# A change to a kernel

A Trainium2 kernel in raw Bass. Each change is traced through the code before it is run; then its result is given, and at the end why.

## The inputs

From the reference program:

~~~python
D_MODEL = 1024
BATCH = 1
SEQ = 256
DEPTH = 2
GRID_W = 64
CTX_LEN = 256
EPS = 1e-6
POOL_WIDTH = 512
POOL_WINDOWS = (2, 4, 8, 16)
POOL_GROUP = POOL_WIDTH // len(POOL_WINDOWS)
HY_WIDTH = 512
HY_EMB = 33
HY_BANDS = (HY_EMB - 1) // 2
HY_FILTER_HIDDEN = 64
MLA_HEADS = 8
QK_NOPE = 64
QK_ROPE = 32
QK_DIM = QK_NOPE + QK_ROPE
V_HEAD = 64
Q_LORA = 384
KV_LORA = 256
MLA_SCALE = QK_DIM ** -0.5
ROPE_BASE = 10000.0
Q_BLOCK = 128
D_FF = 4 * D_MODEL
N_BRANCH = 3
N_MOD = 6
OFF_POOL = 0
OFF_HY = OFF_POOL + POOL_WIDTH
OFF_Q = OFF_HY + 3 * HY_WIDTH
OFF_KV = OFF_Q + Q_LORA
OFF_GATE = OFF_KV + KV_LORA + QK_ROPE
D_IN = OFF_GATE + N_BRANCH * D_MODEL
kernel_name = 'hybrid_pool_hyena_mla_prefix_dit'
~~~

The reference program's inputs, by name, type and shape:

~~~text
x: float32 [1, 256, 1024]
c: float32 [1, 1024]
ctx: float32 [1, 256, 1024]
c_ctx: float32 [1024]
w_mod: float32 [2, 1024, 6144]
b_mod: float32 [2, 6144]
norm1_g: float32 [2, 1024]
norm2_g: float32 [2, 1024]
w_in: float32 [2, 1024, 5792]
pool_w: float32 [2, 4, 128, 128]
pool_scale: float32 [2, 512]
pool_out: float32 [2, 512, 1024]
hy_conv_w: float32 [2, 3, 1536]
hy_conv_b: float32 [2, 1536]
hy_f_w1: float32 [2, 33, 64]
hy_f_b1: float32 [2, 64]
hy_f_freq1: float32 [2, 64]
hy_f_w2: float32 [2, 64, 64]
hy_f_b2: float32 [2, 64]
hy_f_freq2: float32 [2, 64]
hy_f_w3: float32 [2, 64, 1024]
hy_decay: float32 [2, 2, 512]
hy_bias: float32 [2, 512]
hy_out: float32 [2, 512, 1024]
q_norm_g: float32 [2, 384]
w_uq: float32 [2, 384, 768]
kv_norm_g: float32 [2, 256]
w_ukv: float32 [2, 256, 1024]
w_o: float32 [2, 512, 1024]
w_out: float32 [2, 1024, 1024]
w_ff1: float32 [2, 1024, 4096]
w_ff2: float32 [2, 4096, 1024]
final_g: float32 [1024]
~~~

## The kernel

This version passes the check below. Parts that the changes do not touch are left out, as marked.

~~~python
import numpy as np
import concourse.bass as bass
from concourse import mybir
from contextlib import ExitStack
D = 1024
KB = D // 128
GATE_PARTS = {"c0": 0, "c1": 4, "a0": 0, "a1": 2, "a2": 4, "b0": 0, "b1": 3, "b2": 6}
B_PARTS = ("b0", "b1", "b2")
SEQ = 256
CTX = 256
T = SEQ + CTX
DEPTH = 2
EPS = 1e-6
POOL_WINDOWS = (2, 4, 8, 16)
HY = 512
HYB = HY // 128
# ... lines 17 to 19 left out
NOPE = 64
ROPE = 32
QK = NOPE + ROPE
VH = 64
QL = 384
QB = QL // 128
KVL = 256
# ... lines 27 to 30 left out
OFF_HY = 512
OFF_Q = OFF_HY + 3 * HY
OFF_KV = OFF_Q + QL
OFF_GATE = OFF_KV + KVL + ROPE
VECTORS = 6
GROUPS = DEPTH * VECTORS
SLOTS = 4
AHEAD = 3
MOD_FIRST = 2 * KB
PAIR_SLOTS = 4
WAVE = 4
WAVE_BANKS = (2, 3, 0, 1)
MOD_SLOTS = 2
MOD_COLS = D // 4
PAD = 8
NFREQ = 2 * SEQ // 2
SHIFT = 48
ROOM = 64
def _phases():
    out = []
# ... lines 51 to 57 stand in the diff
            ("uq", "MMM"), ("ukv", "MM"), ("gate_c1", "MMMM"),
            ("wo", with_mods("MMmmMMmm")),
            ("pool", with_mods("MMmmMMmm")),
            ("gate_a0", with_mods("MMmm")), ("gate_a1", with_mods("MMmm")), ("pool_w", "M"),
# ... lines 62 to 70 stand in the diff
BANKS_OF = {"wo": 2, "pool_out": 2, "hy_out": 2, "ff2a": 0.5, "ff2b": 0.5, "uq": 2, "ukv": 4, "pool_w": 4}
class Phase:
    def __init__(self, layer, name, pattern, g0, act0, dve0, part0):
        self.layer, self.name = layer, name
        self.g0, self.act0, self.dve0, self.part0 = g0, act0, dve0, part0
        self.per_unit = max(1, BANKS_OF.get(name, 1))
        self.mains = pattern.count("M")
# ... lines 78 to 86 stand in the diff
        j = -1
        for kind in pattern:
            if kind == "M":
                j += 1
                order.append(("main", p.g0 + j))
# ... lines 92 to 102 stand in the diff
        if name in BY_ACT:
            act += p.results
        else:
# ... lines 106 to 111 stand in the diff
    for kind, i in order:
        if kind == "main":
# ... lines 114 to 126 stand in the diff
_COLS, _AT = {}, 0
for _name, _n in [("c", 2 * KB), ("gain", 4 * KB * 2), ("final_g", KB), ("pool_scale", DEPTH * 4),
                  ("conv_w", DEPTH * 3 * 3 * HYB), ("conv_b", DEPTH * 3 * HYB), ("hy_bias", DEPTH * HYB),
                  ("q_g", DEPTH * QB), ("kv_g", DEPTH * KVB), ("b_mod", GROUPS * KB * 2),
                  ("f_b", 2), ("f_freq", 2), ("neg_t", 2), ("not_first", 2), ("eps", 1)]:
    _COLS[_name] = (_AT, _n)
# ... lines 133 to 143 left out
def backbone(nc, x_in, units_in, pairs_in, mod_units_in, params_in, consts_in, fwd_in, inv_in, counts_in, emb_in, f_w12_in,
# ... lines 145 to 147 left out
    ctx = ExitStack()
    with ctx:
        def alloc(scope, name, shape, dt=F):
            return scope.enter_context(nc.sbuf_tensor(name, [128, *shape], dt))
        def by_layer(scope, name, blocks, shifts):
            room = alloc(scope, name, (blocks * T + ROOM,), R)
            return [room[:, at:at + blocks * T].rearrange("p (k t) -> p k t", t=T) for at in shifts]
        def sem(name):
            return ctx.enter_context(nc.semaphore(name))
        def sems(name, n=DEPTH):
            return [sem(f"{name}_{i}") for i in range(n)]
# ... lines 159 to 169 left out
        mods = alloc(ctx, "mods", (GROUPS, KB, 2))
        mod_rows = alloc(ctx, "mod_rows", (MOD_COLS,))
        mod_ring = alloc(ctx, "mod_ring", (MOD_SLOTS, 1024))
# ... lines 173 to 176 left out
        f_rl1 = alloc(ctx, "f_rl1", (DEPTH, HYB))
        f_bias = alloc(ctx, "f_bias", (DEPTH, HYB))
        def param(name, *shape):
            at, n = _COLS[name]
            v = params[:, at:at + n]
# ... lines 182 to 189 left out
        conv_w = param("conv_w", DEPTH, 3, 3 * HYB)
        conv_b = param("conv_b", DEPTH, 3 * HYB)
        hy_bias = param("hy_bias", DEPTH, HYB)
        q_g = param("q_g", DEPTH, QB)
        kv_g = param("kv_g", DEPTH, KVB)
        b_mod = param("b_mod", GROUPS, KB, 2)
# ... lines 196 to 201 left out
        KBYTE = 256
        alloc(ctx, "pad", (32,))
        with ExitStack() as s:
            lat_sq = alloc(s, "lat_sq", (QB + KVB, T))
            alloc(s, "pad_a1", (6 * KBYTE,))
# ... lines 207 to 222 left out
            f_even = [alloc(s, "f_even", (2, HY)), mod_ring[:, 0, :].rearrange("p (a b) -> p a b", b=HY)]
            f_odd = [alloc(s, "f_odd", (2, HY)), mod_ring[:, 1, :].rearrange("p (a b) -> p a b", b=HY)]
            filt0 = alloc(s, "filt0", (FILT,))
            decay = alloc(s, "decay", (2 * HY,))
        with ExitStack() as s:
            pairs_0 = alloc(s, "pairs_0", (2, KB, 256))
            alloc(s, "pad_p", (16 * KBYTE,))
            pairs_1 = alloc(s, "pairs_1", (KB, 256))
        pair_slots = [pairs_0[:, 0, :, :], pairs_0[:, 1, :, :], pairs_1[:, :, :],
                      mod_ring[:, :, :].rearrange("p a b -> p (a b)").rearrange("p (k c) -> p k c", c=256)]
        with ExitStack() as s:
            alloc(s, "pad_n", (16 * KBYTE,))
            normed = alloc(s, "normed", (KB, T))
        with ExitStack() as s:
            alloc(s, "pad_r", (40 * KBYTE,))
            q_pe = alloc(s, "q_pe", (2, T))
            k_pe = alloc(s, "k_pe", (T,))
        with ExitStack() as s:
# ... lines 241 to 251 left out
        with ExitStack() as s:
            alloc(s, "pad_c", (16 * KBYTE,))
            y = alloc(s, "y", (KB, T))
            alloc(s, "pad_d", (16 * KBYTE + 2 * ROOM,))
# ... lines 256 to 261 left out
        with ExitStack() as s:
            alloc(s, "pad_e", (32 * KBYTE,))
            z_t = alloc(s, "z_t", (T // 128, HY))
            alloc(s, "pad_f", (4 * KBYTE + 2 * ROOM,))
            spec_tmp = alloc(s, "spec_tmp", (2, HY))
            x0 = alloc(s, "x0", (HYB, T))
            z = alloc(s, "z", (HYB, T))
# ... lines 269 to 272 left out
            conv_v = sq[:, 0, :]
            mixh_of, mixl_of = ([v.rearrange("p a b -> p (a b)").rearrange("p (s c t) -> p s c t", s=2, t=SEQ) for v in at]
                                for at in (fh_of, fl_of))
            mix = sq[:, :, :].rearrange("p a b -> p (a b)").rearrange("p (c t) -> p c t", t=SEQ)
        with ExitStack() as s:
            hid_h_of = by_layer(s, "hid_h", 16, (0, SHIFT))
# ... lines 279 to 284 stand in the diff
        params_in_s, consts_in_s, h_in_s = sem("params_loaded"), sem("consts_loaded"), sems("h_loaded", 4)
        sine_in_s, f_w3_in_s, ftab_in_s = sem("sine_inputs_loaded"), sem("f_w3_loaded"), sem("ftab_loaded")
        decay_in_s = sems("decay_loaded")
        unit_loaded = sems("unit_loaded", SLOTS)
        hi_ready, lo_ready = sem("weight_hi_ready"), sem("weight_lo_ready")
        unit_done = sem("unit_multiplied")
        part_done = sem("part_multiplied")
        act_bank_free = sem("act_bank_free")
        dve_bank_free = sem("dve_bank_free")
        pair_loaded = sems("pair_loaded", PAIR_SLOTS)
        pair_done, pair_copied, pair_turned = sem("pair_multiplied"), sem("pair_rows_copied"), sem("pair_rows_turned")
        pair_added, pair_ready = sem("pair_added"), sem("pair_ready")
# ... lines 297 to 302 stand in the diff
        mod_ready = sem("mod_ready")
        silu_sig, silu_clear, silu_ready = (sem(n) for n in ("silu_sig", "silu_clear", "silu_ready"))
        h_squared, squares_added, sumsq_ready = sem("h_squared"), sem("squares_added"), sem("sumsq_ready")
        last_squared = sem("last_block_squared")
        std_ready, rstd_ready = sem("std_ready"), sem("rstd_ready")
        normed_dve, normed_pool = sem("normed_by_vector"), sem("normed_by_gpsimd")
        x_hi, x_split = sem("x_hi_ready"), sem("x_split")
        dve_step = sem("dve_step")
        pool_step = sem("pool_step")
        act_step = sem("act_step")
        f_pre, f_arg_ready, f_sin = sem("f_pre"), sem("f_arg_ready"), sem("f_sin")
        f_env, f_parts, f_abs, f_summed = (sem(n) for n in ("f_env", "f_parts", "f_abs", "f_summed"))
        f_saved = [sems("f_saved_0", 5), sems("f_saved_1", 1) * 5]
        f_taps, f_weighted, f_l1, f_l1_ready = sem("f_taps"), sem("f_weighted"), sem("f_l1"), sem("f_l1_ready")
        f_spec, f_copied = sem("f_spec"), sem("f_copied")
        lat_sq_ready = sems("lat_sq_ready")
        lat_sumsq, lat_std, lat_rstd = sems("lat_sumsq"), sems("lat_std"), sems("lat_rstd")
        kpe_rotated, kpe_ready, kpe_spread = sem("kpe_rotated"), sem("kpe_ready"), sems("kpe_spread")
# ... lines 321 to 327 stand in the diff
        pads_clear, pool_hi = sems("pads_clear"), sems("pool_hi")
        tables_loaded, conv_mid, zv_ready, z_transposed, z_copied = (sems(n) for n in ("tables_loaded", "conv_mid", "zv_ready", "z_transposed", "z_copied"))
        z_spec, z_cross, spec_ready, conv_done, hy_mixed, hy_hi, hy_ready = (sems(n) for n in ("z_spec", "z_cross", "spec_ready", "conv_done", "hy_mixed", "hy_hi", "hy_ready"))
        spec_tmp_ready = sems("spec_tmp_ready")
        relu2_ready, hid_hi, hid_ready = sem("relu2_ready"), sem("hid_hi"), sem("hid_ready")
        out_stored = sem("out_stored")
        def streams(layer):
            return [(0, slice(0, SEQ)), (1, slice(SEQ, T))] if layer == 0 else [(0, slice(0, SEQ))]
        def drained(layer, name, count=None):
# ... lines 337 to 344 stand in the diff
            engine.wait_ge(mod_ready, count - MOD_FIRST // KB)
        def unit_width(g):
            return UNIT_WIDTHS.get(g, 1024)
        def wait_result(engine, p, j, i):
            if i == p.per_unit - 1:
                engine.wait_ge(unit_done, p.g0 + j + 1)
# ... lines 351 to 365 left out
        def await_normed(engine, v, m):
            if v < 2 * DEPTH:
                engine.wait_ge(normed_dve, KB * v + m + 1)
            elif m in BY_POOL:
                engine.wait_ge(normed_pool, BY_POOL.index(m) + 1)
# ... lines 371 to 378 left out
        def _(sp):
            sp.dma_start(params[:, :], params_in).then_inc(params_in_s, 16)
            for c in range(4):
                sp.dma_start(h[:, 2 * c:2 * c + 2, :], x_in[:, 2 * c:2 * c + 2, :]).then_inc(h_in_s[c], 16)
            for kind, i in LOADS:
                if kind == "main":
                    if i >= SLOTS:
                        sp.wait_ge(lo_ready, i - SLOTS + 1)
                    n = unit_width(i)
                    sp.dma_start(raw[:, i % SLOTS, 0:n], units_in[i, :, 0:n]).then_inc(unit_loaded[i % SLOTS], 16)
                elif kind == "pair":
                    if i >= PAIR_SLOTS:
# ... lines 391 to 398 stand in the diff
                    sp.dma_start(buffer, mod_units_in[i - MOD_FIRST]).then_inc(loaded, 16)
            for m in BY_POOL[-1], KB - 2:
                await_normed(sp, 2 * DEPTH, m)
            sp.dma_start(out, h[:, :, 0:SEQ]).then_inc(out_stored, 16)
            sp.wait_ge(out_stored, 16)
        @block.gpsimd
        def _(pool):
# ... lines 406 to 474 left out
            for layer in range(DEPTH):
# ... lines 476 to 482 left out
                pool.wait_ge(o_ready[layer], HEADS // 2 * ns)
# ... lines 484 to 488 left out
                for g, w in enumerate(POOL_WINDOWS):
# ... lines 490 to 499 left out
                    at = PAD - w // 2
                    mean = sums[:, (g + 1) % 2, 0:ns, 0:SEQ]
                    chained(pool.tensor_tensor(mean, src[:, :, at:at + SEQ], counts[:, g, 0:ns, :], ALU.mult))
# ... lines 503 to 518 left out
                add_branch(layer, "hy_out")
                squares(2 * layer + 1, layer, "w_out")
                squares(2 * layer + 2, layer, "ff2b")
# ... lines 522 to 524 left out
        def _(act):
# ... lines 526 to 529 left out
                act.wait_ge(act_step, steps[0])
            def split(g):
                if g >= UNITS:
                    return
                if g >= SLOTS:
                    act.wait_ge(unit_done, g - SLOTS + 1)
                act.wait_ge(unit_loaded[g % SLOTS], 16 * (g // SLOTS + 1))
# ... lines 537 to 545 stand in the diff
            def hi_copy(dst, src, wait, value, signal):
                act.wait_ge(wait, value)
                act.activation(dst, src, ACT.Copy).then_inc(signal, 1)
            def std(v):
                n = NORM_T[v]
                if v:
                    act.wait_ge(dve_bank_free, drained((v - 1) // 2, "w_out" if v % 2 else "ff2b"))
                    act.wait_ge(squares_added, added_before(v + 1))
                    act.activation(sq[:, 1, 0:n], h[:, KB - 1, 0:n], ACT.Square).then_inc(last_squared, 1)
# ... lines 555 to 577 left out
            def gates(layer, b):
                p = PHASES[layer, "gate_" + b]
                n = width(layer)
                m0 = GATE_PARTS[b]
                for j in range(p.mains):
                    split(p.g0 + j + AHEAD)
                    act.wait_ge(unit_done, p.g0 + j + 1)
                    act.activation(sig[:, m0 + j, 0:n], ps[:, (p.act0 + j) % 2, 0:n], ACT.Sigmoid).then_inc(act_bank_free, 1)
                    mod_events(p, j)
            def straight(layer, name):
                p = PHASES[layer, name]
                for j in range(p.mains):
                    split(p.g0 + j + AHEAD)
                    yield j, p
                    mod_events(p, j)
# ... lines 593 to 628 left out
            for g in range(2, WAVE):
                split(g)
            for m in range(KB):
# ... lines 632 to 637 left out
                elif m == 1:
                    filter_envelope(0)
                elif m == 4:
# ... lines 641 to 645 left out
            split(WAVE)
# ... lines 647 to 649 left out
            split(WAVE + 1)
# ... lines 651 to 653 left out
            split(WAVE + 2)
            filter_copy(0, 3)
            split(WAVE + 3)
            lat_square(0, 4, 2 + (PHASES[0, "kv"].dve0 + 1) % 2, 4, T)
            filter_copy(0, 4)
            filter_absolutes(1)
            split(2 * WAVE)
            for i in range(5):
                filter_copy(1, i)
            for layer in range(DEPTH):
                n = width(layer)
                ns = n // SEQ
                if layer:
                    i = 0
                    for name, nt in (("q", n), ("kv", T)):
                        for j, p in straight(layer, name):
                            lat_square(layer, i, 2 + (p.dve0 + j) % 2, p.g0 + j, nt)
# ... lines 671 to 698 left out
                for jb, (hd, s) in enumerate(jobs):
# ... lines 700 to 702 left out
                    if jb >= 3:
                        act.wait_ge(pv_done[layer], (jb - 1) // 2)
                    for half in range(2 if jobs[jb][1] == 0 else 1):
                        act.activation(probs_t[jb % 3][:, 2 * half:2 * half + 2, :],
                                       ps[:, 6 + half, :].rearrange("p (k q) -> p k q", q=SEQ), ACT.Copy).then_inc(pt_act[layer], 1)
                for _ in straight(layer, "wo"):
                    pass
                for j, p in straight(layer, "pool"):
                    act.wait_ge(unit_done, p.g0 + j + 1)
# ... lines 712 to 727 left out
                for j, p in straight(layer, "hy"):
                    third, i = divmod(j, HYB)
                    act.wait_ge(unit_done, p.g0 + j + 1)
# ... lines 731 to 740 left out
                for s, b in enumerate(B_PARTS):
                    gates(layer, b)
                    if s < ns:
                        for c in range(HYB):
                            hi_copy(mixh_of[layer][:, s, c, :], mix[:, c, :], hy_mixed[layer], HYB * s + c + 1, hy_hi[layer])
                def y_hi_copy(m):
                    hi_copy(xh_of[layer][:, m, 0:n], y[:, m, 0:n], y_added[layer], KB + m + 1, y_hi[layer])
                for j, p in straight(layer, "hy_out"):
# ... lines 749 to 753 left out
                for _ in straight(layer, "w_out"):
                    pass
                norm(2 * layer + 1)
                for half in "ab":
# ... lines 758 to 761 left out
                    for j, p in straight(layer, "ff1" + half):
                        act.wait_ge(unit_done, p.g0 + j + 1)
# ... lines 764 to 772 left out
        def _(dve):
# ... lines 774 to 784 left out
            def mod_events(p, j):
                for what, v in p.after[j]:
                    if what == "turn":
                        add_mod(v)
            def add_mod(v):
                dve.wait_ge(mod_turned, v + 1 - MOD_FIRST // KB)
# ... lines 791 to 793 left out
            def loop(layer, name, drain=None):
                p = PHASES[layer, name]
                for j in range(p.mains):
                    split(p.g0 + j + AHEAD)
                    if drain is not None:
                        drain(p, j)
                    mod_events(p, j)
            def straight(layer, name):
                p = PHASES[layer, name]
                first_bank = 0 if name in BY_ACT else 2
                r0 = p.act0 if name in BY_ACT else p.dve0
                for j in range(p.mains):
                    split(p.g0 + j + AHEAD)
# ... lines 807 to 809 left out
                    mod_events(p, j)
# ... lines 811 to 822 left out
            def norm(v):
                shift = VECTORS * (v // 2) + 3 * (v % 2)
                vectors_ready(dve, shift + 2)
# ... lines 826 to 868 left out
            def filter_l1(f):
                dve.wait_ge(f_l1, f + 1)
                src = ps[:, 5, 64 + HYB * f:64 + HYB * (f + 1)]
# ... lines 872 to 894 left out
            for g in range(2, WAVE):
                split(g)
            for m in range(KB):
# ... lines 898 to 904 left out
                elif m >= 2:
# ... lines 906 to 908 left out
            for layer in range(DEPTH):
# ... lines 910 to 916 left out
                if layer == 0:
                    for i in range(WAVE):
                        latent(i, WAVE_BANKS[i])
                        split(WAVE + i)
                    latent(WAVE, 2 + (PHASES[0, "kv"].dve0 + 1) % 2)
                    filter_l1(0)
                    split(2 * WAVE)
                    dve.wait_ge(unit_done, PHASES[0, "kpe"].g0 + 1)
                    dve.tensor_copy(k_pe_raw[0:ROPE, :], ps[0:ROPE, 2 + PHASES[0, "kpe"].dve0 % 2, :]).then_inc(dve_bank_free, 1)
# ... lines 926 to 998 left out
                def outputs(jb):
                    hd, s = jobs[jb]
                    if hd % 2:
                        pair = jb // 2
                        dve.wait_ge(pv_done[layer], pair + 1)
# ... lines 1004 to 1006 left out
                        dve.tensor_tensor(fl_of[layer][:, hd // 2, t], src, fh_of[layer][:, hd // 2, t].bitcast(F), ALU.subtract)\
                           .then_inc(o_ready[layer], 1)
# ... lines 1009 to 1020 left out
                def branch_out(name, b):
                    first = {"c": 0, "a": 0, "b": KB}[b]
                    for j, i, p, bank in straight(layer, name):
                        m = 2 * j + i
                        dve.wait_ge(act_bank_free, gate_drained(layer, b, m))
                        if b != "c" and first + m >= 2:
                            dve.wait_ge(y_added[layer], first + m - 1)
# ... lines 1028 to 1052 left out
                def hy_unit(third, i):
                    p = PHASES[layer, "hy"]
                    j = third * HYB + i
                    split(p.g0 + j + AHEAD)
# ... lines 1057 to 1066 left out
                    mod_events(p, j)
                for third in range(3):
                    for i in range(HYB):
# ... lines 1070 to 1073 left out
                def spectra_product(s):
                    dve.wait_ge(z_spec[layer], 4 * (s + 1))
                    if s:
                        dve.wait_ge(conv_done[layer], HYB * s)
# ... lines 1078 to 1085 left out
                def mixed(s):
                    t = slice(s * SEQ, (s + 1) * SEQ)
                    def lo(c):
                        dve.wait_ge(hy_hi[layer], HYB * s + c + 1)
                        dve.tensor_tensor(mixl_of[layer][:, s, c, :], mix[:, c, :], mixh_of[layer][:, s, c, :].bitcast(F), ALU.subtract).then_inc(hy_ready[layer], 1)
                    if s:
                        dve.wait_ge(hy_ready[layer], HYB * s)
                    for c in range(HYB):
                        dve.wait_ge(conv_done[layer], HYB * s + c // 2 * 2 + 2)
                        chained(dve.scalar_tensor_tensor(mix[:, c, :], z[:, c, t], f_bias[:, layer, c:c + 1],
                                                         ps[:, 2 + c // 2, c % 2 * SEQ:(c % 2 + 1) * SEQ], ALU.mult, ALU.add))
                        dve.scalar_tensor_tensor(mix[:, c, :], mix[:, c, :], f_rl1[:, layer, c:c + 1], x0[:, c, t],
                                                 ALU.mult, ALU.mult).then_inc(hy_mixed[layer], 1)
                        if c:
                            lo(c - 1)
                    lo(HYB - 1)
                for s, b in enumerate(B_PARTS):
# ... lines 1103 to 1107 left out
                branch_out("hy_out", "b")
                def residual(gate):
                    def drain(p, j, m):
                        bank = 2 + (p.dve0 + m) % 2
                        dve.wait_ge(unit_done, p.g0 + j + 1)
# ... lines 1113 to 1125 left out
                vectors_ready(dve, VECTORS * layer + 3)
                loop(layer, "w_out", each_unit(residual(VECTORS * layer + 2)))
                norm(2 * layer + 1)
                for half in "ab":
                    r0 = 16 * (2 * layer + (half == "b"))
                    def square(p, j, r0=r0):
                        dve.wait_ge(hid_ready, r0 + j + 1)
# ... lines 1133 to 1137 left out
                        if j == p.mains - 1:
                            hidden_lo(j)
                    def hidden_lo(i, r0=r0):
                        dve.wait_ge(hid_hi, r0 + i + 1)
                        dve.tensor_tensor(hid_l_of[layer][:, i, 0:n], relu2[:, i % 2, 0:n],
                                          hid_h_of[layer][:, i, 0:n].bitcast(F), ALU.subtract).then_inc(hid_ready, 1)
                    if layer == 0 and half == "a":
                        dve.memset(small[:, 2:3], 0.0).then_inc(hid_ready, 2)
                        dve.memset(small[:, 3:4], 0.0).then_inc(relu2_ready, 2)
                    loop(layer, "ff1" + half, square)
                    vectors_ready(dve, VECTORS * layer + 6)
# ... lines 1149 to 1154 left out
        def _(pe):
            def three(dst, w_h, w_l, m_h, m_l, first, last):
                pe.matmul(dst, w_h, m_h, start=first, stop=False)
                pe.matmul(dst, w_h, m_l, start=False, stop=False)
                return pe.matmul(dst, w_l, m_h, start=False, stop=last)
            def cols(slot, at, n=128):
                return wh[:, slot, at:at + n], wl[:, slot, at:at + n]
            def blocks(dst, slot, mh, ml, n, k0=0, count=KB, first=True, last=True, at=0, ready=None):
                for k in range(count):
                    if ready:
                        pe.wait_ge(ready[0], ready[1] + k + 1)
                    if any(mh is v for v in mixh_of):
# ... lines 1167 to 1169 left out
                    mm = three(dst, *cols(slot, at + 128 * k), *moving, first and k == 0, last and k == count - 1)
                return mm
            def mod_unit(i):
                v, k = divmod(i, KB)
                if k == 0 and v >= 4:
                    vectors_ready(pe, v - 1)
# ... lines 1176 to 1179 left out
                                   buffer[:, j * MOD_COLS:(j + 1) * MOD_COLS], start=k == 0, stop=k == KB - 1)
                mm.then_inc(mod_done, 1)
            def turn_mod(v):
                pe.wait_ge(mod_copied, v + 1 - MOD_FIRST // KB)
                for b in range(2):
                    mm = pe.matmul(ps[:, mod_bank(v), MOD_COLS + 8 * b:MOD_COLS + 8 * b + 8], mod_rows[:, b * 128:(b + 1) * 128],
# ... lines 1186 to 1195 stand in the diff
                if m >= 2:
                    pe.wait_ge(pair_added, m - 1)
                for r in range(2):
                    for j in range(4):
                        mm = pe.matmul(ps[32 * j:32 * j + 32, 4 + m % 2, 0:256], silu_wide[:, 4 * r + j, :],
                                       pair_slots[m % PAIR_SLOTS][:, 4 * r + j, :], start=r == 0, stop=r == 1)
# ... lines 1202 to 1208 left out
            def wave_step(layer, k, units, n, ready):
                pe.wait_ge(ready[0], ready[1] + k + 1)
                for g, bank in units:
# ... lines 1212 to 1216 left out
            def wave(layer, units, n, ready):
                for k in range(KB):
                    wave_step(layer, k, units, n, ready)
            def loop(layer, name, main, j0=0):
                p = PHASES[layer, name]
                for j in range(j0, p.mains):
                    pe.wait_ge(lo_ready, p.g0 + j + 1)
                    main(p, j)
                    mod_events(p, j)
            def straight(layer, name):
                p = PHASES[layer, name]
                for j in range(p.mains):
                    pe.wait_ge(lo_ready, p.g0 + j + 1)
                    yield j, p, (p.g0 + j) % SLOTS
                    mod_events(p, j)
# ... lines 1232 to 1245 left out
            def gates(layer, b):
                n = width(layer)
                def main(p, j):
                    bank = act_bank(p, j)
                    blocks(ps[:, bank, 0:n], (p.g0 + j) % SLOTS, xh_of[layer], xl_of[layer], n).then_inc(unit_done, 1)
                loop(layer, "gate_" + b, main)
# ... lines 1252 to 1260 left out
            def filter_spectrum(f, i):
                part, at = [(f_even[f], 0), (f_even[f], 128), (f_odd[f], 2 * NFREQ), (f_odd[f], NFREQ + 128),
# ... lines 1263 to 1268 left out
                for tb in range(2):
                    mm = pe.matmul(ps[:, 7 - o % 2, :], ftab0[:, tb, at:at + 128], part[:, tb, :], start=tb == 0, stop=tb == 1)
                mm.then_inc(f_spec, 1)
            def filter_l1(f):
# ... lines 1273 to 1275 left out
                for c in range(HYB):
                    mm = pe.matmul(ps[:, 5, 64 + HYB * f + c:65 + HYB * f + c], envelope[:, f, 0, c * 128:(c + 1) * 128], ones[:, 0:1],
# ... lines 1278 to 1282 left out
            def warm(count):
                for _ in range(count):
# ... lines 1285 to 1300 left out
            first = [(g, WAVE_BANKS[g]) for g in range(WAVE)]
            for m in range(KB):
                if m + 1 < KB:
                    turn_pair(m + 1)
                wave_step(0, m, first, T, (x_split, 0))
# ... lines 1306 to 1314 left out
            def first_kv():
                p = PHASES[0, "kv"]
                pe.wait_ge(lo_ready, p.g0 + 2)
                bank = dve_bank(p, 1)
                blocks(ps[:, bank, :], (p.g0 + 1) % SLOTS, xh_of[0], xl_of[0], T).then_inc(unit_done, 1)
            def key_pe(layer):
                for j, p, slot in straight(layer, "kpe"):
                    bank = dve_bank(p, j)
                    for k in range(KB):
                        mm = three(ps[0:ROPE, bank, :], *cols(slot, k * ROPE, ROPE), xh_of[layer][:, k, :], xl_of[layer][:, k, :], k == 0, k == KB - 1)
# ... lines 1325 to 1338 left out
            pe.wait_ge(f_copied, 5 * DEPTH)
            pe.wait_ge(dve_bank_free, drained(0, "kv"))
            for layer in range(DEPTH):
                n = width(layer)
                ns = n // SEQ
                if layer:
                    p = PHASES[layer, "q"]
                    wave(layer, [(p.g0 + j, dve_bank(p, j)) for j in range(2)], n, (x_split, 2 * KB * layer))
                    mod_events(p, 0)
                    pe.wait_ge(lo_ready, p.g0 + 3)
                    bank = dve_bank(p, 2)
                    blocks(ps[:, bank, 0:n], (p.g0 + 2) % SLOTS, xh_of[layer], xl_of[layer], n).then_inc(unit_done, 1)
                    for j, p, slot in straight(layer, "kv"):
# ... lines 1352 to 1358 stand in the diff
                        mm = pe.matmul(ps[:, bank, 0:nt], ones, lat_sq[:, first + k, 0:nt], start=k == 0, stop=k == count - 1)
                    mm.then_inc(lat_sumsq[layer], 1)
                for tb in range(T // 128):
                    for k in range(KVB):
                        mm = pe.matmul(ps[:, 7, tb:tb + 1], lat_sq[:, QB + k, tb * 128:(tb + 1) * 128], ones[:, 0:1],
                                       start=k == 0, stop=k == KVB - 1)
# ... lines 1365 to 1369 left out
                for j, p, slot in straight(layer, "uq"):
                    for i in range(2):
                        bank = dve_bank(p, 2 * j + i)
                        blocks(ps[:, bank, 0:n], slot, cqh, cql, n, count=QB, at=i * QL).then_inc((part_done, unit_done)[i], 1)
# ... lines 1374 to 1379 left out
                for j, p, slot in straight(layer, "ukv"):
                    for i in range(4):
                        bank = dve_bank(p, 4 * j + i)
                        if j == 0:
                            mm = blocks(ps[:, bank, :], slot, ckh, ckl, T, count=KVB, at=i * KVL)
                        else:
                            t = slice(128 * i, 128 * i + 128)
                            for k in range(KVB):
                                w_h, w_l = cols(slot, k * 512, 512)
# ... lines 1389 to 1401 left out
                def transposes(jb):
                    keys = T if jobs[jb][1] == 0 else CTX
                    pe.wait_ge(probs_ready[layer], 2 * jb + 2)
                    if jb:
                        pe.wait_ge(pt_act[layer], copies(jb))
                    for kb in range(keys // 128):
                        for qb in range(2):
                            at = (kb % 2) * SEQ + qb * 128
                            mm = pe.transpose(ps[:, 6 + kb // 2, at:at + 128], probs[:, 2 * (jb % 2) + qb, kb * 128:(kb + 1) * 128], ident)
                    mm.then_inc(transposed[layer], 1)
                def weighted_values(pair):
# ... lines 1413 to 1415 left out
                    if pair >= 2:
                        pe.wait_ge(o_ready[layer], pair - 1)
                    pe.wait_ge(pt_act[layer], copies(jb + 1))
# ... lines 1419 to 1423 left out
                    mm.then_inc(pv_done[layer], 1)
                def copies(jb):
                    return 2 * min(jb, HEADS) + max(jb - HEADS, 0)
                pe.wait_ge(q_ready, layer + 1)
                if ns == 2:
                    pe.wait_ge(q_ctx_ready, HEADS)
# ... lines 1430 to 1436 stand in the diff
                for jb in range(len(jobs)):
                    if jb + 2 < len(jobs):
                        scores(jb + 2)
                    transposes(jb)
                    if jb >= 2 and jb % 2 == 0:
                        weighted_values(jb // 2 - 1)
                weighted_values(len(jobs) // 2 - 1)
                def branch_out(name, ready, before):
                    mh, ml = (mixh_of[layer], mixl_of[layer]) if name == "hy_out" else (fh_of[layer], fl_of[layer])
                    for j, p, slot in straight(layer, name):
                        for i in range(2):
                            bank = dve_bank(p, 2 * j + i)
                            blocks(ps[:, bank, 0:n], slot, mh, ml, n, count=4, at=512 * i,
                                   ready=None if j + i else (ready, before)).then_inc((part_done, unit_done)[i], 1)
                branch_out("wo", o_ready[layer], HEADS // 2 * (ns - 1))
                for j, p, slot in straight(layer, "pool"):
                    bank = act_bank(p, j)
                    blocks(ps[:, bank, 0:n], slot, xh_of[layer], xl_of[layer], n).then_inc(unit_done, 1)
                gates(layer, "a0")
                gates(layer, "a1")
                for j, p, slot in straight(layer, "pool_w"):
                    for g in range(4):
                        pe.wait_ge(u_split[layer], g + 1)
                        bank = dve_bank(p, g)
                        three(ps[:, bank, 0:n], *cols(slot, 128 * g), uh[:, g, 0:n], ul[:, g, 0:n], True, True)\
# ... lines 1462 to 1464 left out
                def hy_main(p, j):
                    bank = dve_bank(p, j)
                    blocks(ps[:, bank, 0:n], (p.g0 + j) % SLOTS, xh_of[layer], xl_of[layer], n).then_inc(unit_done, 1)
                loop(layer, "hy", hy_main)
                pe.wait_ge(zv_ready[layer], HYB)
                for tb in range(2 * ns):
                    if tb >= 2:
                        pe.wait_ge(z_copied[layer], tb - 1)
                    for c in range(HYB):
                        mm = pe.transpose(ps[:, 6 + tb % 2, c * 128:(c + 1) * 128], z[:, c, tb * 128:(tb + 1) * 128], ident)
# ... lines 1475 to 1481 stand in the diff
                        pe.wait_ge(spec_tmp_ready[layer], 4 * s)
                        pe.wait_ge(z_cross[layer], 4 * s)
                    for i, at in enumerate((0, 128, NFREQ, NFREQ + 128)):
                        for tb in range(2):
                            mm = pe.matmul(ps[:, 4 + i, :], ftab[:, tb, at:at + 128], z_t[:, 2 * s + tb, :],
                                           start=tb == 0, stop=tb == 1)
                        mm.then_inc(z_spec[layer], 1)
                def inverse(s):
                    pe.wait_ge(spec_ready[layer], 4 * s + 4)
                    if s:
                        pe.wait_ge(hy_mixed[layer], HYB * s)
                    for c in range(HYB):
# ... lines 1494 to 1497 left out
                for s, b in enumerate(B_PARTS):
# ... lines 1499 to 1502 left out
                        inverse(s)
                pe.wait_ge(hy_mixed[layer], HYB * ns)
                branch_out("hy_out", hy_ready[layer], HYB * (ns - 1))
                def out_main(p, j):
                    bank = dve_bank(p, j)
                    blocks(ps[:, bank, 0:n], (p.g0 + j) % SLOTS, xh_of[layer], xl_of[layer], n,
# ... lines 1509 to 1514 stand in the diff
                        blocks(ps[:, bank, 0:n], (p.g0 + j) % SLOTS, xh_of[layer], xl_of[layer], n).then_inc(unit_done, 1)
                    if half == "a":
                        p = PHASES[layer, "ff1a"]
                        wave(layer, [(p.g0 + j, act_bank(p, j)) for j in range(2)], n, (x_split, KB * (2 * layer + 1)))
                        mod_events(p, 0)
                        mod_events(p, 1)
                    loop(layer, "ff1" + half, up, 2 if half == "a" else 0)
                    def down(p, j):
                        before = 2 + 16 * (2 * layer + (half == "b")) + 8 * j
                        if j % 2 == 0:
                            bank = dve_bank(p, j // 2)
                        else:
                            bank = 2 + (p.dve0 + j // 2) % 2
                        blocks(ps[:, bank, 0:n], (p.g0 + j) % SLOTS, hid_h_of[layer], hid_l_of[layer], n, k0=8 * (j % 2),
# ... lines 1529 to 1534 stand in the diff
        v = a.reshape(k // 128, 128, m // cols, cols).transpose(2, 1, 0, 3)
        return v.reshape(m // cols, 128, k // 128 * cols)
    def padded(a):
        return np.concatenate([a, np.zeros((*a.shape[:2], 1024 - a.shape[2]), a.dtype)], axis=2) if a.shape[2] < 1024 else a
    out = []
    for (layer, name), p in PHASES.items():
        w_in = w["w_in"][layer]
        def columns(at, n):
            return split_k(w_in[:, at:at + n], 128)
# ... lines 1544 to 1546 left out
        if name == "q":
            mains = columns(OFF_Q, QL)
        elif name == "kv":
            mains = columns(OFF_KV, KVL)
        elif name == "kpe":
            mains = padded(split_k(w_in[:, OFF_KV + KVL:OFF_GATE], ROPE))
        elif name.startswith("gate_"):
            mains = columns(OFF_GATE + "abc".index(name[5]) * D, D)[GATE_PARTS[name[5:]]:]
        elif name == "uq":
# ... lines 1556 to 1558 left out
            mains = padded(v)
        elif name == "ukv":
            u = w["w_ukv"][layer].reshape(KVL, HEADS, NOPE + VH)
            k = split_k(u[:, :, :NOPE].reshape(KVL, -1), 128).transpose(1, 0, 2).reshape(1, 128, 1024)
            mains = np.concatenate([k, split_k(u[:, :, NOPE:].reshape(KVL, -1), 512)])
        elif name in ("wo", "pool_out", "hy_out"):
            mains = pairs(w[{"wo": "w_o"}.get(name, name)][layer])
        elif name == "pool":
            mains = columns(0, OFF_HY)
        elif name == "pool_w":
            mains = padded(w["pool_w"][layer].transpose(1, 0, 2).reshape(1, 128, 512))
        elif name == "hy":
            x0, x1, v = (columns(OFF_HY + i * HY, HY) for i in range(3))
            mains = np.concatenate([x1, v, x0])
        elif name == "w_out":
            mains = split_k(w["w_out"][layer], 128)
        elif name.startswith("ff1"):
            mains = split_k(w["w_ff1"][layer], 128)["ab".index(name[-1]) * 16:][:16]
        elif name.startswith("ff2"):
            rows = w["w_ff2"][layer].reshape(2, 2, 1024, D)["ab".index(name[-1])]
            v = np.stack([split_k(r, 128) for r in rows], axis=1)
            mains = v.reshape(16, 128, 1024)
        out.extend(mains[:p.mains])
    return np.stack(out)
def _mod_units(w):
    return w["w_mod"].reshape(DEPTH, KB, 128, VECTORS, D).transpose(0, 3, 1, 2, 4).reshape(-1, 128, D)[MOD_FIRST:]
def _pairs(w):
    first = w["w_mod"][0, :, :2 * D].reshape(KB, 128, 2, KB, 128)
    return first.transpose(3, 1, 0, 2, 4).reshape(KB, 128, KB, 256)
def _params(w):
# ... lines 1589 to 1609 left out
    for name, (at, n) in _COLS.items():
        out[:, at:at + n] = cols[name]
    return out
def _tables():
# ... lines 1614 to 1633 left out
    turn = 2 * np.pi * (t * k % n) / n
    c, s = np.cos(turn), -np.sin(turn)
    nyquist = (-1.0) ** np.arange(SEQ)
    s_ny = s.copy()
    s_ny[:, 0] = nyquist
    c_ny = c[:, :128].copy()
# ... lines 1640 to 1645 left out
    at = np.arange(SEQ)
    per = [np.minimum(at + w // 2, SEQ) - np.maximum(at - w // 2, 0) for w in POOL_WINDOWS]
# ... lines 1648 to 1654 left out
def kernel(**inputs):
# ... lines 1656 to 1665 left out
    arrays = {
        "x": tokens.T.reshape(KB, 128, T).transpose(1, 0, 2),
        "units": _units(w),
# ... lines 1669 to 1678 left out
    args = [nc.dram_tensor(k, v.shape, mybir.dt.float32, kind="ExternalInput").ap() for k, v in arrays.items()]
    scratch = nc.dram_tensor("filters", (DEPTH, 128, FILT), mybir.dt.float32, kind="Internal").ap()
    out = nc.dram_tensor("out", (128, KB, SEQ), mybir.dt.float32, kind="ExternalOutput").ap()
# ... lines 1682 to 1684 left out
~~~

## The check

Each version is built for the chip and then run in the instruction-level simulator with its race detector on. The run must end, and the outputs must be finite and agree with the reference within bounds. A version can fail by a data race, a semaphore race, a deadlock, NaN or inf, wrong values, a read of memory that it has not written, or a refusal by the build. The simulator fills memory that was never written with NaN and refuses most reads of bytes that still belong to an earlier tile.

## Change 1, to the kernel above

~~~diff
--- before.py
+++ after.py
@@ -51,7 +51,7 @@
     for layer in range(DEPTH):
         first = layer == 0
         def with_mods(pattern):
-            return pattern if first else pattern.replace("m", "")
+            return pattern if first else pattern.replace("m", "").replace("t", "")
         out += [(layer, *p) for p in [
             ("q", "MMM"), ("kv", "MM"), ("kpe", "M"),
             ("gate_c0", "MMMM"),
@@ -62,9 +62,9 @@
             ("gate_a2", with_mods("MMmmMMmm")), ("pool_out", "MMMM"),
             ("hy", with_mods("MMmmMMmmMMmmMMmmMMMM")), ("gate_b0", "MMM"), ("gate_b1", "MMM"), ("gate_b2", "MM"),
             ("hy_out", "MMMM"),
-            ("w_out", with_mods("MMmmMMmmMMmmMMmm")),
-            ("ff1a", with_mods("MMmmMMmmMMMmmMMMmmMMMmmMMMmm")), ("ff2a", with_mods("MMmmMMmmMMMmmMMMmmMMMmmMMMmm")),
-            ("ff1b", with_mods("MMmmMMmmMMMmmMMMmmMMMmmMMMmm")), ("ff2b", with_mods("MMmmMMmmMMMmmMMMmmMMMmmMMMmm")),
+            ("w_out", "MMMMMMMM" + ("mmmm" + 7 * "t" if first else "mmm" + 5 * "t")),
+            ("ff1a", with_mods("MMMMMMmmMMMmmMMMmmMMmmMM")), ("ff2a", with_mods("MMMMmmMMMmmMMMmmMMmmMMmmMM")),
+            ("ff1b", with_mods("MMMMmmMMMmmMMMmmMMmmMMmmMM")), ("ff2b", with_mods("MM" * 8 + "mmmm" + 5 * "t")),
         ]]
     return out
 BY_ACT = (*("gate_" + b for b in GATE_PARTS), "pool", "ff1a", "ff1b")
@@ -78,9 +78,10 @@
         self.parts = (self.per_unit - 1) * self.mains
         self.results = int(self.mains * BANKS_OF.get(name, 1))
         self.after = [[] for _ in range(self.mains)]
+        self.tail = []
 def plan():
     out, g, act, dve, part = {}, 0, 0, 0, 0
-    mod, turn, order = MOD_FIRST, None, []
+    mod, copy, turn, order = MOD_FIRST, None, None, []
     for layer, name, pattern in _phases():
         p = Phase(layer, name, pattern, g, act, dve, part)
         out[layer, name] = p
@@ -92,11 +93,18 @@
                 if turn is not None:
                     p.after[j].append(("turn", turn))
                     turn = None
+                if copy is not None:
+                    p.after[j].append(("copy", copy))
+                    turn, copy = copy, None
             else:
-                p.after[j].append(("unit", mod))
+                (p.tail if kind == "t" else p.after[j]).append(("unit", mod))
                 order.append(("unit", mod))
                 if mod % KB == KB - 1:
-                    turn = mod // KB
+                    if kind == "t":
+                        copy = mod // KB
+                    else:
+                        p.after[j].append(("copy", mod // KB))
+                        turn = mod // KB
                 mod += 1
         g += p.mains
         part += p.parts
@@ -106,6 +114,10 @@
             dve += p.results
     assert mod == KB * GROUPS and turn is None
     return out, g, order
+def gap_units(layer, name, count):
+    p = PHASES[layer, name]
+    units = [i for what, i in p.after[-1] + p.tail if what == "unit"]
+    return units[-count:]
 def load_order(order):
     at = {what: place for place, what in enumerate(order)}
     keys = []
@@ -114,13 +126,23 @@
             before = i - SLOTS - AHEAD
             key = at["main", before] + 0.25 if before >= 0 else -1.0 + i / 1000
         else:
-            key = at["unit", i - MOD_SLOTS] if i >= MOD_FIRST + MOD_SLOTS else at["main", 4 * WAVE]
+            if i in GAP_SLOTS:
+                layer, name, slot = GAP_SLOTS[i]
+                key = at["main", PHASES[layer, GAP_FREE[name]].g0 + slot] + 0.3
+            else:
+                r = RING.index(i)
+                key = at["unit", RING[r - MOD_SLOTS]] if r >= MOD_SLOTS else at["main", 4 * WAVE]
         keys.append((key, len(keys), kind, i))
     loads = [(kind, i) for _, _, kind, i in sorted(keys)]
     first = [("pair", 0), ("main", 0), ("main", 1), ("pair", 1), ("main", 2), ("main", 3), ("pair", 2), ("pair", 3),
              ("pair", 4), ("pair", 5), ("main", 4), ("pair", 6), ("pair", 7), ("main", 5)]
     return first + [load for load in loads if load not in first]
 PHASES, UNITS, ORDER = plan()
+GAP_FREE = {"w_out": "hy_out", "ff2b": "ff2b"}
+GAP_SLOTS = {i: (layer, name, slot) for layer, name, count in ((0, "w_out", 9), (0, "ff2b", 7), (1, "w_out", 8))
+             for slot, i in enumerate(gap_units(layer, name, count))}
+GAP_COUNTS = {(0, "w_out"): 9, (0, "ff2b"): 16, (1, "w_out"): 24}
+RING = [i for kind, i in ORDER if kind == "unit" and i not in GAP_SLOTS]
 UNIT_WIDTHS = {PHASES[layer, name].g0 + j: n for layer in range(DEPTH) for name, n in (("kpe", KB * ROPE), ("uq", 2 * QL), ("pool_w", 512))
                for j in range(PHASES[layer, name].mains)}
 LOADS = load_order(ORDER)
@@ -279,6 +301,12 @@
             hid_l_of = by_layer(s, "hid_l", 16, (0, SHIFT))
             relu = alloc(s, "relu", (2, T))
             relu2 = alloc(s, "relu2", (2, T))
+        with ExitStack() as s:
+            alloc(s, "pad_g", (48 * KBYTE + 2 * ROOM,))
+            gap_w_out = alloc(s, "gap_w_out", (9, 1024))
+        with ExitStack() as s:
+            alloc(s, "pad_h", (64 * KBYTE + 2 * ROOM,))
+            gap_ff2b = alloc(s, "gap_ff2b", (7, 1024))
         S_BANKS = (4, 5, 2, 3)
         neg_max, row_sum = small[:, 8:12], small[:, 12:16]
         ps = ctx.enter_context(nc.psum_tensor("ps", [128, 8, 512], F))
@@ -297,6 +325,7 @@
         x_squared, x_full = sem("x_squared"), sem("x_full_ready")
         x_paired_pool, x_paired_dve = sem("x_paired_by_gpsimd"), sem("x_paired_by_vector")
         mod_loaded = sems("mod_unit_loaded", MOD_SLOTS)
+        gap_loaded = sem("gap_units_loaded")
         mod_done = sem("mod_unit_multiplied")
         mod_copied = sem("mod_rows_copied")
         mod_turned = sem("mod_rows_turned")
@@ -321,7 +350,7 @@
         q_ctx_ready = sem("q_ctx_ready")
         qpe_rotated, q_ready = sem("qpe_rotated"), sem("q_ready")
         scores_ready, max_ready, exp_done, probs_ready = (sems(n) for n in ("scores_ready", "max_ready", "exp_done", "probs_ready"))
-        transposed, pt_act, pt_dve, pv_done, o_ready = (sems(n) for n in ("transposed", "pt_act", "pt_dve", "pv_done", "o_ready"))
+        transposed, pt_act, pv_done, o_ready = (sems(n) for n in ("transposed", "pt_act", "pv_done", "o_ready"))
         y_added = sems("y_added")
         y_hi, y_split = sems("y_hi"), sems("y_split")
         counts_loaded, pool_mean, u_hi, u_split = (sems(n) for n in ("counts_loaded", "pool_mean", "u_hi", "u_split"))
@@ -337,8 +366,11 @@
             p = PHASES[layer, name]
             return 2 + (p.act0 if name in BY_ACT else p.dve0) + (p.results if count is None else count)
         def mod_slot(i):
-            slot = (i - MOD_FIRST) % MOD_SLOTS
-            return mod_ring[:, slot, :], mod_loaded[slot], 16 * ((i - MOD_FIRST) // MOD_SLOTS + 1)
+            if i in GAP_SLOTS:
+                layer, name, slot = GAP_SLOTS[i]
+                return {"w_out": gap_w_out, "ff2b": gap_ff2b}[name][:, slot, :], gap_loaded, 16 * GAP_COUNTS[layer, name]
+            r = RING.index(i)
+            return mod_ring[:, r % MOD_SLOTS, :], mod_loaded[r % MOD_SLOTS], 16 * (r // MOD_SLOTS + 1)
         def mod_bank(v):
             return 4 + v % 2
         def vectors_ready(engine, count):
@@ -391,8 +423,14 @@
                         sp.wait_ge(pair_done, i - PAIR_SLOTS + 1)
                     sp.dma_start(pair_slots[i % PAIR_SLOTS], pairs_in[i]).then_inc(pair_loaded[i % PAIR_SLOTS], 16)
                 else:
-                    if i >= MOD_FIRST + MOD_SLOTS:
-                        sp.wait_ge(mod_done, i - MOD_FIRST - MOD_SLOTS + 1)
+                    if i in GAP_SLOTS:
+                        layer, name, slot = GAP_SLOTS[i]
+                        if slot == 0 and name == "w_out":
+                            sp.wait_ge(hy_mixed[layer], HYB * (DEPTH - layer))
+                        elif slot == 0:
+                            sp.wait_ge(hid_ready, 2 + 16 * (2 * layer + 2))
+                    elif RING.index(i) >= MOD_SLOTS:
+                        sp.wait_ge(mod_done, RING[RING.index(i) - MOD_SLOTS] - MOD_FIRST + 1)
                     else:
                         sp.wait_ge(f_spec, 5 * DEPTH)
                     buffer, loaded, _ = mod_slot(i)
@@ -537,9 +575,9 @@
                 n = unit_width(g)
                 act.activation(wh[:, g % SLOTS, 0:n], raw[:, g % SLOTS, 0:n], ACT.Copy).then_inc(hi_ready, 1)
             def mod_events(p, j):
-                for what, i in p.after[j]:
-                    if what == "unit" and i % KB == KB - 1:
-                        copy_mod(i // KB)
+                for what, v in p.after[j]:
+                    if what == "copy":
+                        copy_mod(v)
             def copy_mod(v):
                 act.wait_ge(mod_done, KB * (v + 1) - MOD_FIRST)
                 act.activation(mod_rows[:, :], ps[:, mod_bank(v), 0:MOD_COLS], ACT.Copy).then_inc(mod_copied, 1)
@@ -1186,10 +1224,10 @@
                                    pick, start=True, stop=True)
                 mm.then_inc(mod_turned, 1)
             def mod_events(p, j):
-                for what, i in p.after[j]:
+                for what, i in p.after[j] if j < p.mains else p.tail:
                     if what == "turn":
                         turn_mod(i)
-                    else:
+                    elif what == "unit":
                         mod_unit(i)
             def pair(m):
                 pe.wait_ge(pair_loaded[m % PAIR_SLOTS], 16 * (m // PAIR_SLOTS + 1))
@@ -1352,7 +1390,7 @@
                         bank = dve_bank(p, j)
                         blocks(ps[:, bank, :], slot, xh_of[layer], xl_of[layer], T).then_inc(unit_done, 1)
                     key_pe(layer)
-                    vectors_ready(pe, GROUPS)
+                    vectors_ready(pe, GROUPS - 1)
                 for first, count, bank, nt in ((0, QB, 4, n), (QB, KVB, 5, T)):
                     pe.wait_ge(lat_sq_ready[layer], first + count)
                     for k in range(count):
@@ -1430,7 +1468,7 @@
                 pe.wait_ge(kpe_spread[layer], HEADS)
                 pe.wait_ge(act_bank_free, drained(layer, "gate_c1"))
                 if layer:
-                    vectors_ready(pe, GROUPS)
+                    vectors_ready(pe, GROUPS - 1)
                 pe.wait_ge(dve_bank_free, drained(layer, "ukv"))
                 scores(0)
                 scores(1)
@@ -1475,7 +1513,7 @@
                     mm.then_inc(z_transposed[layer], 1)
                 pe.wait_ge(z_copied[layer], 2 * ns)
                 pe.wait_ge(tables_loaded[layer], 48)
-                vectors_ready(pe, GROUPS if layer else MOD_FIRST // KB + 3)
+                vectors_ready(pe, GROUPS - 1 if layer else MOD_FIRST // KB + 3)
                 pe.wait_ge(dve_bank_free, drained(layer, "hy"))
                 def transform(s):
                     if s:
@@ -1509,6 +1547,7 @@
                            ready=None if j else (y_split[layer], 0)).then_inc(unit_done, 1)
                 loop(layer, "w_out", out_main)
                 rms(2 * layer + 1)
+                mod_events(PHASES[layer, "w_out"], KB)
                 for half in "ab":
                     def up(p, j):
                         bank = act_bank(p, j)
@@ -1529,6 +1568,8 @@
                                first=j % 2 == 0, last=j % 2 == 1, ready=(hid_ready, before) if j < 2 else None).then_inc(unit_done, 1)
                     loop(layer, "ff2" + half, down)
                 rms(2 * layer + 2)
+                if layer == 0:
+                    mod_events(PHASES[layer, "ff2b"], 2 * KB)
 def _units(w):
     def split_k(a, cols):
         k, m = a.shape
~~~

### Trace

Step 1. The hunks in order.
- `_phases`: new patterns for `w_out`, `ff1a`, `ff2a`, `ff1b` and `ff2b`, with a new kind `t`. Layer 1 `w_out` now carries mod units.
- `Phase`/`plan`: a `tail` list, a `copy` event, and a turn that can be delayed by one more main.
- `gap_units`, `load_order`, `GAP_*`, `RING`: which buffer each mod unit uses, and when it loads.
- Buffers: `gap_w_out` (9 slots) and `gap_ff2b` (7 slots), laid over other scopes; semaphore `gap_loaded`; `pt_dve` removed.
- `mod_slot` and the SP loads: new waits on `hy_mixed` and `hid_ready`.
- ACT `mod_events`: acts on "copy". PE `mod_events`: acts on "turn" and "unit", and reads the tail.
- PE: three waits go from `GROUPS` to `GROUPS - 1`; tails are emitted after `rms`.

Step 2. Unit count. Do the units total 80, as `assert mod == KB * GROUPS` needs from `MOD_FIRST` = 16? Before `w_out`: wo 4, pool 4, a0 2, a1 2, a2 4, hy 8 give 24, so `w_out` starts at 40. Layer 0 `w_out` has 4+7 = 11 (40..50). ff1a 8 (51..58), ff2a 10 (59..68), ff1b 10 (69..78), ff2b 4+5 = 9 (79..87). Layer 1 `w_out` has 3+5 = 8 (88..95). The end is 96 and the assert holds. Vector 11 ends in a tail; its copy lands on layer 1 ff1a j=0 and its turn on j=1, so `turn is None` also holds.

Step 3. Ring and gap slots. `gap_units` takes 42..50 (9), 81..87 (7) and 88..95 (8). The counts 9, 16, 24 give waits 144, 256 and 384 on `gap_loaded`. Can a later group fill an earlier wait? Group two is issued after `sp.wait_ge(hid_ready, 2 + 16 * (2 * layer + 2))` = 34, which needs ff1b finished. PE passes 144 before ff1a. Group three waits for `hy_mixed[1]` ≥ 4, later still. No mixing. `RING` holds 56 units; unit 51 follows 40 in its slot and waits `mod_done` ≥ 40-16+1 = 25, which is right.

Step 4. SP order. Does the wait on `hy_mixed[0]` ≥ 8 block a load that it depends on? The first gap key is `hy_out` g0 + 0.3, and main g0+7 has key g0 + 0.25, so all mains needed by the mixing are issued first. The `hid_ready` wait at ff2b g0 + 0.3 needs the ff1b mains and the first ff2b mains, likewise issued. No cycle here.

Step 5. Overlay. From the common base, `gap_w_out` covers 48.5 to 84.5 KiB. `x0` lies at 48.5..56.5 and `z` at 56.5..64.5; their last reads are the mixed products, counted by `hy_mixed` 8 (4 in layer 1). `hid_l` reaches 64.5, `relu` 68.5 and `relu2` 72.5, written only after ff1a results, which follow the tail units on PE. `gap_ff2b` covers 64.5..92.5; `relu2` is last read by `hidden_lo`, counted by 34. What else sits above 64.5 in the layer phases, and where `sq` lies, is in lines left out.

Step 6. PSUM. Vector 5 sits half accumulated in bank 5 across `rms(1)`, vector 10 in bank 4 across `rms(2)`, vector 11 in bank 5 across `rms(3)`. A start in the same bank would clear their written bits. The body of `rms` is left out, so this stays open. The reuse guard `vectors_ready(pe, v - 1)` is met: unit 48 (v=6) needs vectors to 4, turned at hy j=16; unit 56 (v=7) needs vector 5.

Step 7. Vector 5 by hand. The tail holds 44..50, and 47 sets `copy` = 5. ff1a j=0 gets ("copy", 5), j=1 gets ("turn", 5). ACT copies after its j=0 result, waiting `mod_done` ≥ 32, which PE issued before the ff1a wave. PE runs `mod_events(p, 0)` and then `mod_events(p, 1)`, so `turn_mod(5)` is emitted, waiting `mod_copied` ≥ 4. DVE adds it at j=1. This vector is served.

Step 8. Vectors 9 and 10 by hand. Unit 79 is an `m` at ff2b j=15: `p.after[15]` gets unit 79 and ("copy", 9), and `turn` = 9. Unit 80 follows; its wait `vectors_ready(pe, 9)` needs vector 8, turned at ff1b j=7. Unit 87 is a `t`, so `copy` = 10. The next main is layer 1 `q` j=0: it appends ("turn", 9), then ("copy", 10), and sets `turn` = 10. Main `q` j=1 appends ("turn", 10). So `q.after[1]` is not empty in layer 1.

Step 9. Does PE emit the events of `q` j=1? The layer 1 code is printed whole: `wave(layer, [(p.g0 + j, dve_bank(p, j)) for j in range(2)], n, ...)`, `mod_events(p, 0)`, `pe.wait_ge(lo_ready, p.g0 + 3)`, the bank, the `blocks` of unit 2, then `for j, p, slot in straight(layer, "kv")`. There is no `mod_events(p, 1)`. `wave` calls only `wave_step`, which is not given the phase; `straight` for kv walks kv's own lists. The call after `rms(2)` passes 2 * KB = 16 = mains and emits only units. ff1a has both calls; `q` has one. `turn_mod(10)` is therefore never issued at this point, nor later.

Step 10. Who waits for it? PE has turned vectors 2..9, so `mod_turned` stands at 8. `add_mod(10)` waits `mod_turned` ≥ 10+1-2 = 9. After `key_pe`, PE runs `vectors_ready(pe, GROUPS - 1)`, that is `mod_ready` ≥ 11-2 = 9. Only vectors 2..9 can be added, giving 8. PE's next turn, of vector 11, lies in layer 1 ff1a, behind this wait. If DVE's left-out `q` code did not call the event at all, `mod_ready` would still be 8. The cycle holds on every schedule: PE waits for `mod_ready` 9, which needs a turn that PE itself must issue later.

Step 11. Remaining places. Consumers in layer 0 and at the layer boundary are served: `norm(1)` needs 5 vectors, ff2 needs 6 (vector 5 added at ff1a j=1), `norm(2)` needs 8 (vector 7 turned at ff2a j=10). The removed `pt_dve` has no printed use.

Step 12. Weighing. The sharing of memory above 64.5 KiB and the bank of `rms` are possible faults that no printed line shows. The missing turn of vector 10 is certain from printed lines. The forecast is that layer 0 completes and PE then stops for ever in layer 1, with DVE waiting on `mod_turned` and the other engines behind them.

Verdict before the run: it deadlocks (chance of passing: 3 in 100).

### Result

The version failed with a data race.

~~~text
RaceCondition: Single-core race (core 0)
WRITE(mod_rows) without proper synchronization with prior op READ(mod_rows) which is PE instruction #3978, but this WRITE is only synchronized with PE instructions through #3974.
Prior Instruction I-9848 :  PE Matmult wait:S[mod_rows_copied]>=8 out=[dt.float32@ps_set+2816:[[4096, 128], [1, 8]]] in=[dt.float32@consts_set+896:[[912, 128], [1, 8]], dt.float32@mod_rows_set:[[256, 128], [1, 128]]] start_tensor_calc=True stop_tensor_calc=True tile_size=(128, 128) tile_position=(0, 0) 
Current Instruction I-2277 : ACT Activation wait:S[mod_unit_multiplied]>=72 out=[dt.float32@mod_rows_set:[[256, 128], [1, 256]]] in=[dt.float32@ps_set+2048:[[4096, 128], [1, 256]], 0, 1, 0] func=ActivationFunctionType.Copy  update:S[mod_rows_copied]++1
~~~

## Trying a fix

The ACT write waits for `mod_unit_multiplied` >= 72, which is `copy_mod(10)`: 8 * 11 - 16. The PE read waits for `mod_rows_copied` >= 8, which is `turn_mod(9)`: 10 - 2. Both use the single `mod_rows`. The new `tail` of `ff2b` lets PE multiply unit 87 before `turn_mod(9)` in layer 1 `q`, so the 72 no longer implies that the turn has read the rows. Formerly a vector's last unit followed the previous turn on PE. The copy needs a wait for the previous turn's `mod_turned`, v - 2. Placed in `copy_mod`, this covers every vector and keeps the tails. Steps 8 to 10 name a second fault: `q` j=1 holds ("turn", 10), and PE never emits it. A `mod_events(p, 1)` must follow the wave.

~~~diff
--- before.py
+++ after.py
@@ -581,4 +581,6 @@
             def copy_mod(v):
                 act.wait_ge(mod_done, KB * (v + 1) - MOD_FIRST)
+                if v > MOD_FIRST // KB:
+                    act.wait_ge(mod_turned, v - MOD_FIRST // KB)
                 act.activation(mod_rows[:, :], ps[:, mod_bank(v), 0:MOD_COLS], ACT.Copy).then_inc(mod_copied, 1)
             def hi_copy(dst, src, wait, value, signal):
@@ -1384,4 +1386,5 @@
                     wave(layer, [(p.g0 + j, dve_bank(p, j)) for j in range(2)], n, (x_split, 2 * KB * layer))
                     mod_events(p, 0)
+                    mod_events(p, 1)
                     pe.wait_ge(lo_ready, p.g0 + 3)
                     bank = dve_bank(p, 2)
~~~

For vector 10 the copy waits for `mod_turned` >= 8, raised by `turn_mod(9)`, whose own wait for 8 copies is already met. PE then emits `turn_mod(10)`, which waits for that copy; ACT reaches it after `q` j=0, whose matmuls are issued, so no cycle shows. The DVE side of `q` j=1 is left out and likely generic. The remaining risks are the bank of `rms` under half-summed vectors and the overlay above 64.5 KiB. Chance of passing: 77 in 100.

The patched version passed the check.

The run confirms that the two edits together pass; the second was never tested alone, and nothing was run on a chip. The wait in `copy_mod` cures the race. For the other vectors PE's order already gave it, so there it only repeats. The one order it takes away, the copy of vector 10 before turn 9, is the order that raced. Turning vector 9 on PE before the `ff2b` tail is another place to mend, which was not tried. That DVE serves `q` j=1 was a guess at left-out lines.

## Why change 1 failed

A count of other work on the reading engine guards a buffer only if that work is issued after the read. Before the change the turn preceded the next vector's last unit in PE order, so `mod_done` covered it.

The second fault has its own rule: every event that the plan lists needs a call that issues it, ahead of any wait on the same engine that needs its result.

The Trainium skill's overview says that engines run in parallel and synchronize only through semaphores, so a chip is exposed too: vector 10's rows can replace vector 9's before the turn.

The trace in hindsight. Step 8 wrote that `q` j=0 "appends ("turn", 9), then ("copy", 10)" and went on without asking what keeps ACT's copy behind PE's turn. `copy_mod` printed only a wait on `mod_done`, and units 80 to 87 stand before the turn on PE. That was enough to see the race. Step 7 checked that a copy comes before its own turn, never that the previous turn comes before the next copy.

Steps 9 and 10 hold by the printed code, but their hang was not run, since the race was reported first. The patched version issues the missing turn after the wave and passes, which agrees with them without testing that fault alone.

Step 6 is wrong on one number: `hy` has 12 mains, so vector 4 is turned at j=8, not j=16.

To carry over. When a producer's copy and a consumer's read of a single buffer are moved apart in a schedule, check that the next copy is still ordered after the previous read, by a wait of its own or by one that implies it.
